# A change to a kernel

A Trainium2 kernel in raw Bass. Each change is traced through the code before it is run; then its result is given, and at the end why.

## The inputs

From the reference program:

~~~python
D_MODEL = 1024
BATCH = 1
SEQ = 128
DEPTH = 4
DEC_BATCH = 1
DEC_SEQ = 512
PAST_LEN = 128
GRID_W = 64
N_MIXERS = 3
N_HEADS = 16
N_KV_HEADS = 4
HEAD_DIM = D_MODEL // N_HEADS
Q_PER_KV = N_HEADS // N_KV_HEADS
QKV_DIM = (N_HEADS + 2 * N_KV_HEADS) * HEAD_DIM
WINDOW = 128
BLOCK = 128
ROPE_THETA = 10000.0
POOL_WINDOWS = (2, 4, 8, 16)
N_POOL_GROUPS = 4
POOL_GROUP_DIM = D_MODEL // N_POOL_GROUPS
N_FFT_GROUPS = 4
FFT_GROUP_DIM = D_MODEL // N_FFT_GROUPS
D_FF = ((8 * D_MODEL // 3 + 127) // 128) * 128
CONV_W = 3
EPS = 1e-6
NEG_INF = -1e30
N_ATTN_LAYERS = (DEPTH + 2) // 3
N_POOL_LAYERS = (DEPTH + 1) // 3
N_FFT_LAYERS = DEPTH // 3
kernel_name = 'hybrid_diffusion_prefix_trunk_step'
_drawn_inputs = setup_inputs
def setup_inputs(seed: int = 0) -> dict:
    key = jax.random.key(seed)
    ks = jax.random.split(key, 24)
    def nrm(k, shape, scale=1.0):
        return jax.random.normal(k, shape, jnp.float32) * scale
    cache_shape = (DEC_BATCH, N_ATTN_LAYERS, PAST_LEN, N_KV_HEADS, HEAD_DIM)
    return {
        'x_prompt': nrm(ks[0], (BATCH, SEQ, D_MODEL)),
        'x_sample': nrm(ks[1], (DEC_BATCH, DEC_SEQ, D_MODEL)),
        'cache_k': nrm(ks[2], cache_shape),
        'cache_v': nrm(ks[3], cache_shape),
        'c': nrm(ks[4], (DEC_BATCH, D_MODEL)),
        'c_ctx': nrm(ks[5], (D_MODEL,)),
        'norm_mix': 1.0 + nrm(ks[6], (DEPTH, D_MODEL), 0.1),
        'norm_ffn': 1.0 + nrm(ks[7], (DEPTH, D_MODEL), 0.1),
        'ada_w': nrm(ks[8], (DEPTH, D_MODEL, 6 * D_MODEL), 0.5 * D_MODEL ** -0.5),
        'ada_b': nrm(ks[9], (DEPTH, 6 * D_MODEL), 0.02),
        'attn_w_qkv': nrm(ks[10], (N_ATTN_LAYERS, D_MODEL, QKV_DIM), D_MODEL ** -0.5),
        'attn_q_norm': 1.0 + nrm(ks[11], (N_ATTN_LAYERS, HEAD_DIM), 0.1),
        'attn_k_norm': 1.0 + nrm(ks[12], (N_ATTN_LAYERS, HEAD_DIM), 0.1),
        'attn_sink': nrm(ks[13], (N_ATTN_LAYERS, N_HEADS)),
        'attn_w_o': nrm(ks[14], (N_ATTN_LAYERS, N_HEADS * HEAD_DIM, D_MODEL), (N_HEADS * HEAD_DIM) ** -0.5),
        'pool_w': nrm(ks[15], (N_POOL_LAYERS, N_POOL_GROUPS, POOL_GROUP_DIM, POOL_GROUP_DIM), POOL_GROUP_DIM ** -0.5),
        'pool_scale': 1.0 + nrm(ks[16], (N_POOL_LAYERS, D_MODEL), 0.1),
        'fnet_w': nrm(ks[17], (N_FFT_LAYERS, D_MODEL, D_MODEL), D_MODEL ** -0.5),
        'ffn_w_in': nrm(ks[18], (DEPTH, D_MODEL, 2 * D_FF), D_MODEL ** -0.5),
        'ffn_conv_w': nrm(ks[19], (DEPTH, CONV_W, 2 * D_FF), CONV_W ** -0.5),
        'ffn_conv_b': nrm(ks[20], (DEPTH, 2 * D_FF), 0.02),
        'ffn_w_out': nrm(ks[21], (DEPTH, D_FF, D_MODEL), D_FF ** -0.5),
    }
def setup_inputs(seed=0):
    import zlib
    import numpy as np
    out = dict(_drawn_inputs(seed))
    spreads = {}
    factors = {'cache_k': 3.174, 'attn_q_norm': 8.0, 'attn_sink': 8.0, 'ffn_conv_b': 5.079}
    for name, (base, spread) in spreads.items():
        noise = np.random.default_rng([zlib.crc32(name.encode()), seed]).standard_normal(out[name].shape)
        drawn = base * np.exp(spread * noise) if base else spread * noise
        out[name] = __import__('jax').numpy.asarray(drawn.astype(out[name].dtype))
    for name, factor in factors.items():
        out[name] = (out[name] * factor).astype(out[name].dtype)
    return out
~~~

## The kernel

This version passes the check below. Parts that the changes do not touch are left out, as marked.

~~~python
from contextlib import ExitStack
import numpy as np
import concourse.bass as bass
from concourse import mybir
F32 = mybir.dt.float32
F32R = mybir.dt.float32r
ALU = mybir.AluOpType
ACT = mybir.ActivationFunctionType
P = 128
D = 1024
KT = D // P
LAT, CTX = 512, 128
LAT0, CTX0 = 1, 514
NT = 644
NH = NT // 2
DEPTH = 4
KINDS = ("attn", "pool", "fnet", "attn")
HD = 64
# ... lines 19 to 21 left out
HALF = FT // 2
# ... lines 23 to 32 left out
MIX_UNITS = {"attn": 20, "pool": 0, "fnet": 8}
FFN_UNITS = 2 * (2 * HALF + KT)
FIRST_CHUNKS = 2 * D // AW
COND_COLS = 62
ROW_COLS = 32
SH0 = NT - 2
# ... lines 39 to 44 stand in the diff
        self.eng, self.sem, self.n, self.off = eng, sem, 0, 0
    def link(self, ins):
        self.n += 1
# ... lines 48 to 54 left out
def build(nc, t):
    with ExitStack() as ctx:
        def sb(name, shape, dt=F32, stack=None):
            return (stack or ctx).enter_context(nc.sbuf_tensor(name, shape, dt))
        def sem(name):
            return ctx.enter_context(nc.semaphore(name))
        x = sb("x", [P, KT, NT])
        h_hi = sb("h_hi", [P, KT, NT], F32R)
        h_lo = sb("h_lo", [P, KT, NT], F32R)
# ... lines 64 to 69 left out
        mods = [sb(f"mods{s}", [P, 48, 2]) for s in range(2)]
        ada_bias = sb("ada_bias", [P, DEPTH, 48, 2])
        gains = sb("gains", [P, DEPTH, 2, KT, 2])
# ... lines 73 to 75 left out
        conv = sb("conv", [P, DEPTH * 2 * FT, 4])
# ... lines 77 to 85 left out
        u_pad = [sb(f"u_pad{s}", [P, NT + 2]) for s in range(2)]
        rstd = sb("rstd", [P, NT])
        rms = sb("rms", [P, 5, 2])
        inv_rms = sb("inv_rms", [P, 5, 2])
        with ExitStack() as a:
            sq = [sb(f"sq{s}", [P, NT], F32, a) for s in range(2)]
            sq_sum = sb("sq_sum", [P, NT], F32, a)
            inv_wide = sb("inv_wide", [P, 5, P], F32, a)
            sb("unused", [P, NT - 5 * P], F32, a)
            xn = [sb(f"xn{s}", [P, NT], F32, a) for s in range(2)]
        with ExitStack() as a:
            conv_out = [sb(f"conv_out{s}", [P, NT], F32, a) for s in range(2)]
            gate_act = sb("gate_act", [P, NT], F32, a)
            prod = sb("prod", [P, NT], F32, a)
            scaled = [sb(f"scaled{s}", [P, NT], F32, a) for s in range(2)]
        with ExitStack() as a:
            sb("unused_attn", [P, 4 * (NT + 4)], F32, a)
            third_prob = sb("prob2", [P, 2, 516], F32, a)
        tmp_store = sb("tmp_store", [P, 6 * (NT + 12)])
        with ExitStack() as a:
            f_hi = sb("f_hi", [P, HALF, NT], F32R, a)
            f_lo = sb("f_lo", [P, HALF, NT], F32R, a)
        with ExitStack() as a:
            qkv = sb("qkv", [P, 12, NT], F32, a)
# ... lines 110 to 120 left out
        with ExitStack() as a:
            z = [sb(f"z{s}", [P, 5 * P], F32, a) for s in range(2)]
            h_whole = sb("h_whole", [P, KT, NT], F32, a)
            sb("unused_pool", [P, 2 * HALF * NT + 16 - 10 * P - KT * NT], F32, a)
# ... lines 125 to 138 left out
        assert stage_store is not None and tmp_store is not None
        ps = ctx.enter_context(nc.psum_tensor("ps", [P, 8, 512], F32))
        INV_LAT, INV_CTX = 4, 5
# ... lines 142 to 146 left out
        x_in = sem("x_in")
        stage_in = sem("stage_in")
        raw_in = [sem(f"raw_in{s}") for s in range(2)]
# ... lines 150 to 155 stand in the diff
        sq_added = sem("sq_added")
        sum_done = sem("sum_done")
        heads_summed = sem("heads_summed")
# ... lines 159 to 168 left out
        xn_made = sem("xn_made")
        hh_made = sem("hh_made")
        hl_made = sem("hl_made")
# ... lines 172 to 199 left out
        pool_done = sem("pool_done")
        pool_taken = sem("pool_taken")
# ... lines 202 to 214 left out
        def sq_base(layer, second):
            return SQ0[layer] + (KT + (10 if KINDS[layer] == "attn" else 0) if second else 0)
        def low_base(layer, second):
            return KT * (2 * layer + second - (layer > 1 or (layer == 1 and second)))
        def rms_base(layer, second):
            return RMS0[layer] + (1 + (10 if KINDS[layer] == "attn" else 0) if second else 0)
        def last_update(layer, second, kk):
            return UNIT0[layer] + (MIX_UNITS[KINDS[layer]] if second else 0) - KT + kk
        def explicit(layer, second):
            return KINDS[layer] in ("pool", "fnet") and not second
# ... lines 225 to 231 left out
        for layer, kind in enumerate(KINDS):
# ... lines 233 to 250 left out
        TOKEN_BLOCKS = [LAT0 + P * n for n in range(LAT // P)] + [CTX0]
# ... lines 252 to 261 left out
        def _(sp):
            def load_unit(u, par, k, src):
                if not isinstance(u, int) or u >= 2:
                    sp.wait_ge(lo_made, u - 1)
                sp.dma_start(w_raw[par][:, 0:k, :], src).then_inc(raw_in[par], 16)
# ... lines 267 to 270 left out
            def load_chunk(c, par, src):
                if not isinstance(c, int) or c >= 2:
                    sp.wait_ge(ada_mm, c - 1)
                sp.dma_start(ada_w[par][:], src).then_inc(ada_in[par], 16)
# ... lines 275 to 295 left out
            for layer, kind in enumerate(KINDS):
                u0 = UNIT0[layer]
                if layer and kind != "pool":
                    load_units(u0, 2)
                    sp.wait_ge(unit_done, u0)
# ... lines 301 to 324 left out
                for half in range(2):
                    ub = u0 + MIX_UNITS[kind] + half * (2 * HALF + KT)
# ... lines 327 to 332 left out
                    with sp.Fori(0, HALF // 2) as i:
                        for n in range(4):
                            load_unit(i * 4 + (ub + n), n % 2, KT, looped(t["w_in"], KT, i * 4 + (up_row + n)))
                            if n % 2 and layer + 1 < DEPTH:
                                if kind == "pool":
# ... lines 338 to 340 left out
                    load_units(ub + 2 * HALF - 2, 2)
                    if layer + 1 < DEPTH:
                        for c in range(c0 + HALF - 1, c0 + HALF + 1):
                            load_chunk(c, c % 2, chunk_rows(c))
                    with sp.Fori(0, KT // 2) as i:
                        for n in range(2):
                            load_unit(i * 2 + (ub + 2 * HALF + n), n, HALF,
                                      looped(t["w_out"], HALF, i * 2 + ((2 * layer + half) * KT + n)))
                    if half and layer + 1 < DEPTH and KINDS[layer + 1] == "pool":
                        sp.wait_ge(ada_mm, NCH * (layer + 2))
                        sp.dma_start(ada_w[0][:], t["w_pool"]).then_inc(w_pool_in, 16)
            for o in range(KT):
                wait_taken(sp, UNIT0[DEPTH] - KT + o)
# ... lines 354 to 356 left out
        def _(pool):
# ... lines 358 to 365 left out
            for hx in (h_hi, h_lo):
                for a0, n in PADS:
                    pool.memset(hx[:, :, a0:a0 + n].bitcast(F32), 0.0).then_inc(setup_done, 1)
            for layer in range(DEPTH):
                for second in (False, True):
# ... lines 371 to 376 left out
                    if KINDS[layer] == "attn" and not second:
# ... lines 378 to 381 left out
                        for w in range(w0, w0 + 40):
# ... lines 383 to 388 left out
                                pool.wait_ge(t_done, 2 * (w - 2))
                            pool.tensor_copy(prob[w % 3][:, :, end:end + 1].rearrange("p h c -> p (h c)"),
# ... lines 391 to 402 stand in the diff
                    b_hi, b_lo = rhs(kk)
                    for n, (w, b) in enumerate(((w_hi, b_hi), (w_hi, b_lo), (w_lo, b_hi))):
                        for hf in range(2):
# ... lines 406 to 412 stand in the diff
                return f_hi[:, kk, :], f_lo[:, kk, :]
            def unit_pair(u, layer, second):
                def tile(s, kk):
                    if kk == 0:
                        pe.wait_ge(lo_made, u + s + 1)
                        if u:
                            wait_taken(pe, u - 2 + s)
                    pe.wait_ge(hl_made, low_base(layer, second) + kk + 1)
                    for n, (w, b) in enumerate(((w_hi, h_hi), (w_hi, h_lo), (w_lo, h_hi))):
                        for hf in range(2):
                            mm = pe.matmul(ps[:, 2 * s + hf, 0:NH], w[s][:, kk, :],
                                           b[:, kk, hf * NH:(hf + 1) * NH],
                                           start=(kk == 0 and n == 0), stop=(kk == KT - 1 and n == 2))
                    if kk == KT - 1:
                        mm.then_inc(unit_done, 1)
                together = 5
                for kk in range(together):
                    tile(0, kk)
                    tile(1, kk)
                sum_squares(layer, second)
                for s in range(2):
                    for kk in range(together, KT):
                        tile(s, kk)
                        if (s, kk) == (1, 5):
                            turn_back(rms_base(layer, second))
            def block_sums(src, sel, cols):
                for tb in range(5):
                    at = TOKEN_BLOCKS[tb]
                    c0 = SUMS.start + 2 * tb
                    mm = pe.matmul(ps[:, INV_CTX, c0:c0 + cols], src[:, at:at + P], sel, start=True, stop=True)
                return mm
            def turn_back(r):
                pe.wait_ge(inv_made, r + 1)
                for tb in range(5):
                    out = ps[:, INV_LAT, tb * P:(tb + 1) * P] if tb < 4 else ps[:, INV_CTX, 0:P]
                    mm = pe.transpose(out, inv_wide[:, tb, :], ident[:])
                mm.then_inc(inv_turned, 1)
            def sum_squares(layer, second):
                m = 2 * layer + second
                pe.wait_ge(sq_added, (KT - 1) * (m + 1))
                if m:
                    pe.wait_ge(rstd_made, m)
                if second and KINDS[layer] == "attn":
                    pe.wait_ge(ol_made, 40 * (layer // 3 + 1))
                block_sums(sq_sum, ones[:], 1).then_inc(sum_done, 1)
# ... lines 458 to 464 left out
            def turn_heads(layer, i):
                turn_back(RMS0[layer] + 1 + i)
            def chunk_turn(c):
                return c // 2 if c < 2 else c // 2 - (FIRST_CHUNKS - 2) // 2
            def ada_multiply(batch, b, par, turn, out=ADA_APART):
# ... lines 470 to 472 left out
                else:
                    weights = ada_w[par]
                    pe.wait_ge(ada_in[par], turn * 16 + 16)
# ... lines 476 to 479 left out
                for r in range(2):
                    for j in range(4):
                        mm = pe.matmul(out[0][32 * j:32 * j + 32, :],
# ... lines 483 to 485 left out
                mm.then_inc(ada_mm, 1)
            def ada_turn(batch, out=ADA_APART):
                pe.wait_ge(ada_row, batch + 1)
                for n in range(CT):
                    mm = pe.matmul(out[1][:, n * ROW_COLS:(n + 1) * ROW_COLS], ada_rows[:, n * P:(n + 1) * P],
                                   pick[:], start=True, stop=True)
                mm.then_inc(ada_col, 1)
# ... lines 493 to 499 left out
            for layer, kind in enumerate(KINDS):
                u0 = UNIT0[layer]
                if explicit(layer, False):
                    sum_squares(layer, False)
# ... lines 504 to 510 stand in the diff
                        if n >= 3:
                            turn_heads(layer, n - 3)
                    sum_heads(layer, 9)
                    for v in range(2):
                        if v or a:
                            pe.wait_ge(v_ready, 2 * a + v)
                        for tb in range(5):
                            at = TOKEN_BLOCKS[tb]
                            mm = pe.transpose(ps[:, 6 + tb // 4, (tb % 4) * P:(tb % 4 + 1) * P],
                                              qkv[:, V0 + v, at:at + P], ident[:])
                        mm.then_inc(v_turned, 1)
# ... lines 522 to 526 left out
                    def scores(w):
# ... lines 528 to 532 left out
                        for hd in range(2):
# ... lines 534 to 538 left out
                            mm = pe.matmul(out[:, lo:hi], q, qkv[rows, K0 + ga, first:first + hi - lo],
                                           start=True, stop=True)
                            if nb < 4:
                                mm = pe.matmul(out[:, 384:512], q, ck[rows, ga, :], start=True, stop=True)
                            mm.then_inc(s_done, 1)
                    def turn(w):
                        nb, _ = WORK[w - w0]
                        for hd in range(2):
# ... lines 547 to 551 left out
                            for b in BLOCKS[nb]:
                                mm = pe.transpose(ps[:, 4 + hd, b * P:(b + 1) * P],
                                                  prob[w % 3][:, hd, b * P:(b + 1) * P], ident[:])
                            mm.then_inc(t_done, 1)
                    def values(w):
# ... lines 557 to 561 left out
                        for b in BLOCKS[nb]:
                            for hd in range(2):
                                kv = slice(HD * (2 * ga + hd), HD * (2 * ga + hd + 1))
                                v = cv[:, kv] if b == 3 else v_tok[:, nb - 1 + b, kv]
                                mm = pe.matmul(out_bank(layer, w)[HD * hd:HD * hd + HD, :], v,
                                               probT[w % 2][hd][:, b * P:(b + 1) * P],
                                               start=(b == BLOCKS[nb][0]), stop=(b == BLOCKS[nb][-1]))
                        mm.then_inc(o_done, 1)
                    scores(w0)
                    for w in range(w0, w0 + 42):
# ... lines 572 to 578 left out
                        if c is not None:
                            ada_multiply(1, c - FIRST_CHUNKS, c % 2, chunk_turn(c), ADA_SHARED)
                        if layer == 0 and w == 36:
# ... lines 582 to 588 stand in the diff
                        pe.wait_ge(w_pool_in, 16)
                        pe.wait_ge(hh_made, KT * 2 * layer + 2 * g + 2)
                        pe.wait_ge(rstd_made, 2 * layer + 1)
                        if n >= 2:
                            pe.wait_ge(z_made, n - 1)
                        for tb in range(5):
                            at = TOKEN_BLOCKS[tb]
                            for kk in range(2):
                                mm = pe.matmul(ps[:, 4 + 2 * par + tb // 4, (tb % 4) * P:(tb % 4 + 1) * P],
                                               h_whole[:, 2 * g + kk, at:at + P], ada_w[0][:, n, kk * P:(kk + 1) * P],
                                               start=(kk == 0), stop=(kk == 1))
                        mm.then_inc(z_done, 1)
                    def pooling(n):
                        par, g = n % 2, n // 2
                        pe.wait_ge(pool_in, 16)
                        pe.wait_ge(z_made, n + 1)
                        if n < 2:
                            wait_taken(pe, u0 - 2 + n)
                        else:
                            pe.wait_ge(pool_taken, n - 1)
                        for tb in range(5):
                            t0, t1 = POOL_SPAN[tb] if tb < 4 else (0, CTX)
                            mm = pe.matmul(ps[:, 2 * par + tb // 4, t0:t1], z[par][:, tb * P:(tb + 1) * P],
                                           pool_tab[:, g, POOL_AT[tb]:POOL_AT[tb] + t1 - t0],
                                           start=(tb in (0, 4)), stop=(tb in (3, 4)), skip_group_check=True)
                        mm.then_inc(pool_done, 1)
# ... lines 615 to 619 left out
                else:
                    pe.wait_ge(tabl_made, 2)
                    for g in range(4):
                        for tb in range(5):
                            e = 7 * g + tb
                            if tb == 0:
                                pe.wait_ge(hl_made, low_base(layer, False) + 2 * g + 2)
# ... lines 627 to 633 left out
                            at = TOKEN_BLOCKS[tb]
                            for kk in range(2):
                                for n, (hx, tab) in enumerate(((h_hi, tab_hi), (h_hi, tab_lo), (h_lo, tab_hi))):
                                    mm = pe.matmul(ps[:, 4 + tb % 4, :], hx[:, 2 * g + kk, at:at + P],
                                                   tab[:, kk, :], start=(kk == 0 and n == 0),
                                                   stop=(kk == 1 and n == 2))
                            mm.then_inc(ft_mm, 1)
# ... lines 641 to 644 left out
                        for c in range(2):
# ... lines 646 to 656 left out
                            for part in range(2):
                                col = part * 256 + c * P
                                mm = pe.matmul(ps[:, 2 * c + 1, 0:CTX], ab_ctx[:, col:col + P],
                                               ctx_tab[:, part * P:part * P + P], start=(part == 0),
                                               stop=(part == 1))
# ... lines 662 to 675 stand in the diff
                    batch = 2 + 2 * layer + half
                    if not last:
                        ada_multiply(batch, 0, 0, chunk_turn(c0))
                    if last:
                        with pe.Fori(0, HALF // 2) as i:
                            for n in range(4):
                                u = ub + 2 + n
                                unit(i * 4 + u, n % 2, KT, h_tiles, None, i * 2 + u // 2)
                    else:
                        for n in range(2, 2 * HALF):
                            unit(ub + n, n % 2, KT, h_tiles, None, (ub + n) // 2)
# ... lines 687 to 693 left out
                    unit(ub + 2 * HALF, 0, HALF, f_tiles, gated, (ub + 2 * HALF) // 2)
                    if not last:
                        ada_turn(batch)
                    unit(ub + 2 * HALF + 1, 1, HALF, f_tiles, None, (ub + 2 * HALF) // 2)
                    with pe.Fori(0, KT // 2 - 1) as i:
                        for n in range(2):
                            u = i * 2 + (ub + 2 * HALF + 2 + n)
                            unit(u, n, HALF, f_tiles, None, i + (ub + 2 * HALF + 2) // 2)
        @block.scalar
        def _(act):
            def split_hi(u, par, k, turn):
                if not isinstance(u, int) or u >= 2:
                    act.wait_ge(unit_done, u - 1)
                act.wait_ge(raw_in[par], turn * 16 + 16)
                act.activation(w_hi[par][:, 0:k, :], w_raw[par][:, 0:k, :], ACT.Copy).then_inc(hi_made, 1)
# ... lines 709 to 711 left out
            def square_free(layer, second, kk):
# ... lines 713 to 718 left out
                elif m:
                    act.wait_ge(sq_added, (KT - 1) * m)
                    if second and KINDS[layer] == "attn":
# ... lines 722 to 725 left out
            def square_tile(layer, second, kk):
                if layer == 0 and not second:
                    act.wait_ge(x_in, 16)
                elif KINDS[layer] == "pool" and second:
                    act.wait_ge(pool_taken, kk + 1)
# ... lines 731 to 741 left out
            def gained(layer, second, tiles):
                m = 2 * layer + second
                shift = 24 if second else 0
# ... lines 745 to 751 stand in the diff
                    op.then_inc(hh_made, 1)
            def norm(layer, second, first=0):
                m = 2 * layer + second
                if not explicit(layer, second):
                    gained(layer, second, range(first, KT))
                root(rms_base(layer, second), sum_done, m + 1, 1.0 / D, 1)
            def shifted(layer, tiles):
                md = mods[layer % 2]
                for kk in tiles:
                    act.wait_ge(xn_made, KT * (layer - 1) + kk + 1)
                    for at, n, cnd in STREAMS:
                        dst = h_whole if KINDS[layer] == "pool" else h_hi
                        op = act.activation(dst[:, kk, at:at + n], xn[kk % 2][:, at:at + n], ACT.Identity,
                                            bias=md[:, kk, cnd:cnd + 1])
                    op.then_inc(hh_made, 1)
            def high_tables(rows):
                for n in rows:
                    act.wait_ge(tab_in[0 if n < 4 else 1], 16)
                    act.activation(tab_hi[:, n, :], tab_raw[:, (n + 6) % 10, :], ACT.Copy).then_inc(tabh_made, 1)
# ... lines 771 to 774 left out
                square_tile(0, False, kk)
                if kk >= KT - 2:
                    split_hi(kk - KT + 2, kk - KT + 2, units[0][0], 0)
# ... lines 778 to 784 stand in the diff
                        i = n - K0
                        if i >= 1:
                            root(RMS0[layer] + i, heads_summed, 10 * a + i, 1.0 / HD, 2)
                        split_next(u0 + n)
                        wait_taken(act, u0 + n)
# ... lines 790 to 793 left out
                        for at, nn, cnd in JOINED:
                            src, bias = scaled[n % 2][:, at:at + nn], scaled[n % 2][:, SH0 + cnd:SH0 + cnd + 1]
                            if i >= 0:
                                op = act.activation(sq[i % 2][:, at:at + nn], src, ACT.Square, bias=bias)
                                if cnd:
                                    op.then_inc(sq_made, 1)
                            op = act.activation(qkv[:, n, at:at + nn], src, ACT.Identity, bias=bias)
# ... lines 801 to 814 left out
                    def turned(w):
# ... lines 816 to 819 left out
                        for hd in range(2):
                            act.wait_ge(t_done, 2 * w + hd + 1)
                            act.activation(probT[w % 2][hd][:, b0:b1], ps[:, 4 + hd, b0:b1],
                                           ACT.Copy).then_inc(pt_made, 1)
                    def out_hi(w):
                        nb, tile = WORK[w - w0]
                        act.wait_ge(o_done, w + 1)
                        act.activation(h_hi[:, tile, TOKEN_BLOCKS[nb]:TOKEN_BLOCKS[nb] + P],
                                       out_bank(layer, w), ACT.Copy).then_inc(oh_made, 1)
# ... lines 829 to 835 left out
                if kind == "pool":
                    shifted(layer, range(4))
                    for g in range(4):
                        for n in (2 * g, 2 * g + 1):
# ... lines 840 to 842 left out
                            act.activation(z[n % 2][:], z_product(n % 2), ACT.Copy).then_inc(z_made, 1)
                        if g < 2:
# ... lines 845 to 851 stand in the diff
                    act.wait_ge(tabl_made, 10)
                    for g in range(4):
                        for tb in range(5):
                            act.wait_ge(ft_mm, 7 * g + tb + 1)
                            act.activation(ab_hi[:, tb, :] if tb < 4 else ab_ctx[:], ps[:, 4 + tb % 4, :],
                                           ACT.Copy).then_inc(fth_made, 1)
                        for c in range(2):
                            act.wait_ge(ft_mm, 7 * g + 5 + c + 1)
                            act.activation(h_hi[:, 2 * g + c, LAT0:LAT0 + LAT], ps[:, 2 * c, :], ACT.Copy)
                            act.activation(h_hi[:, 2 * g + c, CTX0:CTX0 + CTX], ps[:, 2 * c + 1, 0:CTX],
                                           ACT.Copy).then_inc(fth_made, 1)
                        if g < 2:
                            shifted(layer, (2 * g + 4, 2 * g + 5))
# ... lines 865 to 875 stand in the diff
                    act.wait_ge(taken[par], half_u + 1)
                    act.wait_ge(conv_done, v + 1)
                    act.wait_ge(prod_made, pair + 1)
                    for at, n, cnd in STREAMS:
                        op = act.activation(u_pad[par][:, at + 1:at + 1 + n], scaled[par][:, at:at + n],
                                            ACT.Identity, bias=scaled[par][:, SH0 + cnd:SH0 + cnd + 1])
# ... lines 882 to 884 left out
                    act.activation(conv_out[par][:], u_pad[par][:, 1:NT + 1], ACT.Identity,
# ... lines 886 to 888 left out
                    if par == 0:
                        act.wait_ge(conv_done, v + 3)
                        act.activation(gate_act[:], conv_out[0][:], ACT.Silu).then_inc(silu_made, 1)
                for half in range(2):
                    ub = u0 + MIX_UNITS[kind] + half * (2 * HALF + KT)
                    v0 = (2 * layer + half) * 2 * HALF
                    with act.Fori(0, HALF // 2) as i:
                        for n in range(4):
                            up_step(i * 4 + (ub + n), n % 2, i * 2 + (ub + n) // 2,
                                    i * 2 + (v0 + n) // 2, i * 4 + (v0 + n), KT)
                    for n in range(2 * HALF - 2, 2 * HALF):
                        up_step(ub + n, n % 2, (ub + n) // 2, (v0 + n) // 2, v0 + n, HALF)
                    ud = ub + 2 * HALF
                    if half == 0 or layer + 1 == DEPTH:
# ... lines 903 to 907 left out
                    else:
# ... lines 909 to 911 left out
                        with act.Fori(0, KT // 2 - 2) as i:
                            for n in range(2):
                                act.wait_ge(taken[n], i + (ud + 2) // 2 + 1)
                                act.wait_ge(sq_added, i * 2 + ((KT - 1) * 2 * (layer + 1) + n))
                                split_hi(i * 2 + (ud + n + 4), n, HALF, i + (ud + 4) // 2)
                                act.activation(sq[n][:], x[:, bass.ds(i * 2 + (2 + n), 1), :].rearrange(
# ... lines 918 to 924 stand in the diff
                    act.wait_ge(unit_done, UNIT0[layer + 1])
                    high_tables(range(4))
        @block.vector
        def _(dve):
            own = Chain(dve, dve_own)
            def split_lo(u, par, k):
                dve.wait_ge(hi_made, u + 1)
                dve.tensor_tensor(w_lo[par][:, 0:k, :], w_raw[par][:, 0:k, :], w_hi[par][:, 0:k, :].bitcast(F32),
                                  ALU.subtract).then_inc(lo_made, 1)
# ... lines 934 to 941 left out
            def ada_add(batch, layer, c0, n_chunks, out=ADA_APART):
# ... lines 943 to 945 left out
                dve.tensor_tensor(mods[layer % 2][:, tiles, :].rearrange("p (b n) c -> p b n c", n=CT), cols,
# ... lines 947 to 957 left out
            def gain(layer, second):
                m = 2 * layer + second
                md = mods[layer % 2]
                dve.wait_ge(ada_done, m + 1 if layer == 0 else 2 * layer + 1 + second)
                sc = 32 if second else 8
                dve.scalar_tensor_tensor(gain_now[:], md[:, sc:sc + KT, :], 1.0,
                                         gains[:, layer, int(second), :, :], ALU.add, ALU.mult).then_inc(gain_made, 1)
                dve.wait_ge(gain_made, m + 1)
                if KINDS[layer] == "pool" and not second:
                    own.link(dve.tensor_tensor(pool_gate[:], md[:, 16:16 + KT, :], pool_scale[:], ALU.mult))
            def gained_low(layer, second, tiles):
                m = 2 * layer + second
# ... lines 970 to 978 stand in the diff
                                                      h_hi[:, kk, at:at + n].bitcast(F32),
                                                      ALU.mult, ALU.subtract)
                    op.then_inc(hl_made, 1)
            def norm(layer, second, first=0):
                m = 2 * layer + second
                r = rms_base(layer, second)
                if first == 0:
                    gain(layer, second)
                if m == 0:
                    dve.wait_ge(x_in, 16)
                if not explicit(layer, second):
                    gained_low(layer, second, range(first, KT))
                invert(r, 1)
                dve.wait_ge(inv_turned, r + 1)
                dve.tensor_copy(rstd[:, LAT0:LAT0 + LAT], ps[:, INV_LAT, :])
                dve.tensor_copy(rstd[:, CTX0:CTX0 + CTX], ps[:, INV_CTX, 0:CTX]).then_inc(rstd_made, 1)
                dve.wait_ge(rstd_made, m + 1)
            def normed_tiles(layer, tiles):
                base, md = KT * 2 * layer, mods[layer % 2]
                for kk in tiles:
                    if kk >= 2:
                        if KINDS[layer] == "pool":
                            dve.wait_ge(hh_made, base + kk - 1)
                        else:
                            dve.wait_ge(hl_made, low_base(layer, False) + kk - 1)
                    for at, n, cnd in STREAMS:
                        op = dve.scalar_tensor_tensor(xn[kk % 2][:, at:at + n], x[:, kk, at:at + n],
                                                      gain_now[:, kk, cnd:cnd + 1], rstd[:, at:at + n],
                                                      ALU.mult, ALU.mult)
                    op.then_inc(xn_made, 1)
                if KINDS[layer] == "pool":
                    return
                for kk in tiles:
                    dve.wait_ge(hh_made, base + kk + 1)
                    dve.wait_ge(xn_made, KT * (layer - 1) + kk + 1)
                    for at, n, cnd in STREAMS:
                        op = dve.scalar_tensor_tensor(h_lo[:, kk, at:at + n], xn[kk % 2][:, at:at + n],
                                                      md[:, kk, cnd:cnd + 1],
                                                      h_hi[:, kk, at:at + n].bitcast(F32), ALU.add, ALU.subtract)
                    op.then_inc(hl_made, 1)
            def rescale(u, par):
                dve.wait_ge(unit_done, u + 1)
                dve.tensor_tensor(halves(scaled[par][:]), product(par), halves(rstd[:]),
                                  ALU.mult).then_inc(taken[par], 1)
            def update(u, par, o, gate):
                dve.wait_ge(unit_done, u + 1)
                for at, n, bank, col, cnd in ((1, NH - 1, 0, 1, 0), (NH, LAT + 1 - NH, 1, 0, 0),
                                              (CTX0, CTX, 1, CTX0 - NH, 1)):
                    if isinstance(o, int):
                        xt, gt = x[:, o, at:at + n], gate[:, o, cnd:cnd + 1]
                    else:
                        xt = x[:, bass.ds(o, 1), at:at + n].rearrange("p a n -> p (a n)")
                        gt = gate[:, bass.ds(o, 1), cnd]
                    op = dve.scalar_tensor_tensor(xt, ps[:, 2 * par + bank, col:col + n], gt, xt,
                                                  ALU.mult, ALU.add)
                op.then_inc(taken[par], 1)
# ... lines 1035 to 1041 left out
            for layer, kind in enumerate(KINDS):
                u0 = UNIT0[layer]
                def split_tables(rows):
                    for n in rows:
                        dve.wait_ge(tabh_made, n + 1)
                        dve.tensor_tensor(tab_lo[:, n, :], tab_raw[:, (n + 6) % 10, :], tab_hi[:, n, :].bitcast(F32),
# ... lines 1048 to 1054 stand in the diff
                if kind == "fnet":
                    split_tables(range(4, 10))
                gate = pool_gate if kind == "pool" else mods[layer % 2][:, 16:16 + KT, :]
                if kind == "attn":
# ... lines 1059 to 1077 left out
                    for n in range(12):
# ... lines 1079 to 1082 left out
                        rescale(u0 + n, n % 2)
                        split_next(u0 + n)
# ... lines 1085 to 1121 left out
                    def out_lo(w):
# ... lines 1123 to 1125 left out
                        dve.tensor_tensor(h_lo[:, tile, cols], out_bank(layer, w),
                                          h_hi[:, tile, cols].bitcast(F32), ALU.subtract).then_inc(ol_made, 1)
# ... lines 1128 to 1135 left out
                            ada_copy(1, NCH, ADA_SHARED)
                        if layer == 0 and w == 37:
                            ada_add(1, 0, FIRST_CHUNKS, NCH - FIRST_CHUNKS, ADA_SHARED)
# ... lines 1139 to 1149 stand in the diff
                        for g in range(4):
                            for tb in range(4):
                                dve.wait_ge(fth_made, 7 * g + tb + 1)
                                dve.tensor_tensor(ab_lo[:, tb, :], ps[:, 4 + tb % 4, :],
                                                  ab_hi[:, tb, :].bitcast(F32), ALU.subtract).then_inc(ftl_made, 1)
                            for c in range(2):
                                dve.wait_ge(fth_made, 7 * g + 5 + c + 1)
                                for at, n, cnd in STREAMS:
                                    op = dve.tensor_tensor(h_lo[:, 2 * g + c, at:at + n],
                                                           ps[:, 2 * c + cnd, 0:n],
                                                           h_hi[:, 2 * g + c, at:at + n].bitcast(F32), ALU.subtract)
                                op.then_inc(ftl_made, 1)
# ... lines 1162 to 1177 stand in the diff
                                    op = dve.scalar_tensor_tensor(x[:, n, at:at + m], ps[:, 2 * (n % 2) + cnd, 0:m],
# ... lines 1179 to 1185 stand in the diff
                    dve.wait_ge(out_sent, 32 * (layer // 3 + 1))
                def up_step(u, par, v, pair, tile, k_next, batch=None):
                    isint = isinstance(v, int)
                    cw = (lambda n: conv[:, v, n:n + 1]) if isint else (lambda n: conv[:, bass.ds(v, 1), n])
                    rescale(u, par)
                    split_lo(u + 2, par, k_next)
                    dve.wait_ge(conv_init, v + 1)
                    own.link(dve.scalar_tensor_tensor(conv_out[par][:], u_pad[par][:, 0:NT], cw(0),
                                                      conv_out[par][:], ALU.mult, ALU.add))
                    dve.scalar_tensor_tensor(conv_out[par][:], u_pad[par][:, 2:NT + 2], cw(2), conv_out[par][:],
                                             ALU.mult, ALU.add).then_inc(conv_done, 1)
                    if par == 1:
# ... lines 1198 to 1207 left out
                        dve.tensor_tensor(fl, prod[:], fh.bitcast(F32), ALU.subtract).then_inc(fl_made, 1)
                        if batch is not None:
                            ada_copy(batch, (batch + 1) * (NCH // 2))
                for half in range(2):
                    ub = u0 + MIX_UNITS[kind] + half * (2 * HALF + KT)
                    v0 = (2 * layer + half) * 2 * HALF
                    batch = 2 + 2 * layer + half
                    with dve.Fori(0, HALF // 2) as i:
                        own.enter(i, 6)
                        for n in range(4):
                            up_step(i * 4 + (ub + n), n % 2, i * 4 + (v0 + n), i * 2 + (v0 + n) // 2,
                                    i * 2 + n // 2, KT)
                    own.leave(HALF // 2)
                    for n in range(2 * HALF - 2, 2 * HALF):
                        up_step(ub + n, n % 2, v0 + n, (v0 + n) // 2, n // 2, HALF, None if last else batch)
                    ud = ub + 2 * HALF
# ... lines 1224 to 1228 left out
                    with dve.Fori(0, KT // 2 - 2) as i:
                        for n in range(2):
                            update(i * 2 + (ud + 2 + n), n, i * 2 + (2 + n), gate)
# ... lines 1232 to 1242 stand in the diff
    p = np.arange(P)
    tok = np.arange(LAT)
    d = p % HD
# ... lines 1246 to 1282 left out
def lay_out(i):
    def token_columns(lat, ctx_rows):
        out = np.zeros((P, KT, NT), np.float32)
        for rows, at in ((lat, LAT0), (ctx_rows, CTX0)):
            out[:, :, at:at + len(rows)] = rows.T.reshape(KT, P, len(rows)).transpose(1, 0, 2)
# ... lines 1288 to 1347 left out
~~~

## The check

Each version is built for the chip and then run in the instruction-level simulator with its race detector on. The run must end, and the outputs must be finite and agree with the reference within bounds. A version can fail by a data race, a semaphore race, a deadlock, NaN or inf, wrong values, a read of memory that it has not written, or a refusal by the build. The simulator fills memory that was never written with NaN and refuses most reads of bytes that still belong to an earlier tile. The race detector takes semaphore waits and drains, with what follows from them, as order. Queue order serves between TensorE's matmuls and transposes, except in the row-tile case below; on another engine it does not order a compute instruction's write after an earlier compute instruction's read, whatever the distance. It also counts as data races, when nothing orders them, two engines on one PSUM bank and 32-partition quadrant, reads included; two matmuls from different row tiles of one tiling mode into one bank and quadrant; and two Pool instructions in which different Q7 cores both read or both write the same 16 partitions, the cores being counted from each operand's start partition. A wait on an engine's compute instruction covers its earlier compute instructions. Most reads of SBUF or PSUM bytes last written under another tensor's name are refused, padding included.

## Change 1, to the kernel above

~~~diff
--- before.py
+++ after.py
@@ -39,6 +39,7 @@
 UNIT0 = [sum(MIX_UNITS[k] + FFN_UNITS for k in KINDS[:i]) for i in range(DEPTH + 1)]
 SQ0 = [sum(2 * KT + (10 if k == "attn" else 0) for k in KINDS[:i]) for i in range(DEPTH)]
 RMS0 = [sum(2 + (10 if k == "attn" else 0) for k in KINDS[:i]) for i in range(DEPTH)]
+HFREE0 = [(KT - 1) * sum(k != "pool" for k in KINDS[:i]) for i in range(DEPTH)]
 STREAMS = ((LAT0, LAT, 0), (CTX0, CTX, 1))
 class Chain:
     def __init__(self, eng, sem):
@@ -150,6 +151,7 @@
         hi_made = sem("hi_made")
         lo_made = sem("lo_made")
         unit_done = sem("unit_done")
+        h_free = sem("h_free")
         taken = [sem(f"taken{s}") for s in range(2)]
         setup_done = sem("setup_done")
         sq_made = sem("sq_made")
@@ -391,12 +393,12 @@
                                              sink_col[:, a, head:head + 5:4]).then_inc(sink_put, 1)
         @block.tensor
         def _(pe):
-            def unit(u, par, k, rhs, ready=None, prior=None, middle=None):
+            def unit(u, par, k, rhs, ready=None, prior=None, middle=None, at=None, frees=False):
                 pe.wait_ge(lo_made, u + 1)
                 if prior is None or not isinstance(prior, int) or prior > 0:
                     pe.wait_ge(taken[par], prior)
                 for kk in range(k):
-                    if middle and kk == k // 2:
+                    if middle and kk == (k // 2 if at is None else at):
                         middle()
                     if ready:
                         ready(kk)
@@ -406,7 +408,18 @@
                             mm = pe.matmul(ps[:, 2 * par + hf, 0:NH], w[par][:, kk, :],
                                            b[:, hf * NH:(hf + 1) * NH],
                                            start=(kk == 0 and n == 0), stop=(kk == k - 1 and n == 2))
+                    if frees and kk < k - 1:
+                        mm.then_inc(h_free, 1)
                 mm.then_inc(unit_done, 1)
+            def first_units(u, layer, second):
+                def made(kk):
+                    pe.wait_ge(hl_made, low_base(layer, second) + kk + 1)
+                if KINDS[layer] == "pool":
+                    pe.wait_ge(pool_taken, KT - 1)
+                unit(u, 0, KT, h_tiles, made, u // 2, lambda: sum_squares(layer, second), 6)
+                if KINDS[layer] == "pool":
+                    pe.wait_ge(pool_taken, KT)
+                unit(u + 1, 1, KT, h_tiles, None, u // 2, lambda: turn_back(rms_base(layer, second)), 3)
             def h_tiles(kk):
                 return h_hi[:, kk, :], h_lo[:, kk, :]
             def f_tiles(kk):
@@ -504,7 +517,10 @@
                     turn_back(rms_base(layer, False))
                 if kind == "attn":
                     a = layer // 3
-                    unit_pair(u0, layer, False)
+                    if layer:
+                        first_units(u0, layer, False)
+                    else:
+                        unit_pair(u0, layer, False)
                     for n in range(2, 12):
                         unit(u0 + n, n % 2, KT, h_tiles, None, (u0 + n) // 2,
                              (lambda: sum_heads(layer, n - 3)) if n >= 3 else None)
@@ -582,7 +598,7 @@
                             ada_turn(1, ADA_SHARED)
                     pe.wait_ge(ol_made, 40 * (a + 1))
                     for n in range(12, 20):
-                        unit(u0 + n, n % 2, KT, h_tiles, None, (u0 + n) // 2)
+                        unit(u0 + n, n % 2, KT, h_tiles, None, (u0 + n) // 2, frees=(n == 19))
                 elif kind == "pool":
                     def group_product(n):
                         par, g = n % 2, n // 2
@@ -662,14 +678,14 @@
                             mm.then_inc(ft_mm, 1)
                     pe.wait_ge(ftl_made, 24)
                     for n in range(KT):
-                        unit(u0 + n, n % 2, KT, h_tiles, None, (u0 + n) // 2)
+                        unit(u0 + n, n % 2, KT, h_tiles, None, (u0 + n) // 2, frees=(n == KT - 1))
                 last = layer + 1 == DEPTH
                 for half in range(2):
                     ub = u0 + MIX_UNITS[kind] + half * (2 * HALF + KT)
                     c0 = NCH * (layer + 1) + half * NCH // 2
                     fl0 = (2 * layer + half) * HALF
                     if half == 0:
-                        unit_pair(ub, layer, True)
+                        first_units(ub, layer, True)
                     else:
                         unit(ub, 0, KT, h_tiles, None, ub // 2)
                         unit(ub + 1, 1, KT, h_tiles, None, ub // 2)
@@ -745,7 +761,12 @@
                 for kk in tiles:
                     if kk == 0:
                         act.wait_ge(gain_made, m + 1)
-                        act.activation(h_hi[:, :, SH0:NT], mods[layer % 2][:, shift:shift + KT, :], ACT.Copy)
+                    if second and KINDS[layer] != "pool":
+                        if kk < KT - 1:
+                            act.wait_ge(h_free, HFREE0[layer] + kk + 1)
+                        else:
+                            act.wait_ge(unit_done, UNIT0[layer] + MIX_UNITS[KINDS[layer]])
+                    act.activation(h_hi[:, kk, SH0:NT], mods[layer % 2][:, shift + kk, :], ACT.Copy)
                     for at, n, cnd in STREAMS:
                         op = act.activation(h_hi[:, kk, at:at + n], x[:, kk, at:at + n], ACT.Identity,
                                             scale=gain_now[:, kk, cnd:cnd + 1])
@@ -778,7 +799,7 @@
             act.wait_ge(const_in, 16 * len(CONSTS))
             for layer, kind in enumerate(KINDS):
                 u0 = UNIT0[layer]
-                norm(layer, False, 1 if layer and not explicit(layer, False) else 0)
+                norm(layer, False, KT - 1 if layer and not explicit(layer, False) else 0)
                 if kind == "attn":
                     a = layer // 3
                     for n in range(12):
@@ -845,7 +866,9 @@
                             shifted(layer, (2 * g + 4, 2 * g + 5))
                         for n in (2 * g, 2 * g + 1):
                             square_tile(layer, True, n)
-                    norm(layer, True)
+                        if g:
+                            gained(layer, True, (2 * g - 2, 2 * g - 1))
+                    norm(layer, True, KT - 2)
                 if kind == "fnet":
                     shifted(layer, range(4))
                     high_tables(range(4, 10))
@@ -865,11 +888,10 @@
                 if kind != "pool":
                     for n in range(KT):
                         if n == KT - 1:
-                            act.wait_ge(unit_done, u0 + MIX_UNITS[kind])
-                            gained(layer, True, (0,))
+                            gained(layer, True, range(KT - 1))
                         split_next(u0 + MIX_UNITS[kind] - KT + n)
                         square_tile(layer, True, n)
-                    norm(layer, True, 1)
+                    norm(layer, True, KT - 1)
                 def up_step(u, par, half_u, pair, v, k_next):
                     isint = isinstance(v, int)
                     split_hi(u + 2, par, k_next, half_u + 1)
@@ -918,7 +940,7 @@
                                     "p a n -> p (a n)"), ACT.Square).then_inc(sq_made, 1)
                         for n in range(KT - 2, KT):
                             if n == KT - 1 and not explicit(layer + 1, False):
-                                gained(layer + 1, False, (0,))
+                                gained(layer + 1, False, range(KT - 1))
                             split_next(ud + n)
                             square_tile(layer + 1, False, n)
                 if layer + 1 < DEPTH and KINDS[layer + 1] == "fnet":
@@ -970,9 +992,8 @@
                 shift = 24 if second else 0
                 for kk in tiles:
                     dve.wait_ge(hh_made, KT * m + kk + 1)
-                    if kk == 0:
-                        dve.tensor_tensor(h_lo[:, :, SH0:NT], mods[layer % 2][:, shift:shift + KT, :],
-                                          h_hi[:, :, SH0:NT].bitcast(F32), ALU.subtract)
+                    dve.tensor_tensor(h_lo[:, kk, SH0:NT], mods[layer % 2][:, shift + kk, :],
+                                      h_hi[:, kk, SH0:NT].bitcast(F32), ALU.subtract)
                     for at, n, cnd in STREAMS:
                         op = dve.scalar_tensor_tensor(h_lo[:, kk, at:at + n], x[:, kk, at:at + n],
                                                       gain_now[:, kk, cnd:cnd + 1],
@@ -1048,7 +1069,7 @@
                                           ALU.subtract).then_inc(tabl_made, 1)
                 if kind == "fnet":
                     split_tables(range(4))
-                norm(layer, False, 1 if layer and not explicit(layer, False) else 0)
+                norm(layer, False, KT - 1 if layer and not explicit(layer, False) else 0)
                 if kind in ("pool", "fnet"):
                     normed_tiles(layer, (0, 1))
                     normed_tiles(layer, (2, 3))
@@ -1139,11 +1160,11 @@
                     if layer == 0:
                         dve.wait_ge(ada_done, 2)
                     for n in range(12, 20):
+                        if n == 18:
+                            gain(layer, True)
                         if n == 19:
-                            gain(layer, True)
+                            gained_low(layer, True, range(KT - 1))
                         update(u0 + n, n % 2, n - 12, gate)
-                        if n == 19:
-                            gained_low(layer, True, (0,))
                         split_next(u0 + n)
                 else:
                     if kind == "fnet":
@@ -1162,16 +1183,21 @@
                             if g < 2:
                                 normed_tiles(layer, (2 * g + 4, 2 * g + 5))
                         for n in range(KT):
+                            if n == KT - 2:
+                                gain(layer, True)
                             if n == KT - 1:
-                                gain(layer, True)
+                                gained_low(layer, True, range(KT - 1))
                             update(u0 + n, n % 2, n, gate)
-                            if n == KT - 1:
-                                gained_low(layer, True, (0,))
                             split_next(u0 + n)
                     else:
                         for g in range(4):
                             if g < 2:
                                 normed_tiles(layer, (2 * g + 4, 2 * g + 5))
+                            if g == 1:
+                                dve.wait_ge(xn_made, KT * layer)
+                                gain(layer, True)
+                            if g >= 2:
+                                gained_low(layer, True, (2 * g - 4, 2 * g - 3))
                             for n in (2 * g, 2 * g + 1):
                                 dve.wait_ge(pool_done, n + 1)
                                 for at, m, cnd in STREAMS:
@@ -1179,7 +1205,8 @@
                                                                   gate[:, n, cnd:cnd + 1], x[:, n, at:at + m],
                                                                   ALU.mult, ALU.add)
                                 op.then_inc(pool_taken, 1)
-                norm(layer, True, 0 if kind == "pool" else 1)
+                        gained_low(layer, True, (KT - 4, KT - 3))
+                norm(layer, True, KT - 2 if kind == "pool" else KT - 1)
                 gate = mods[layer % 2][:, 40:40 + KT, :]
                 last = layer + 1 == DEPTH
                 if kind == "attn":
@@ -1232,11 +1259,11 @@
                             split_lo(i * 2 + (ud + 4 + n), n, HALF)
                     early = half and not last and not explicit(layer + 1, False)
                     for n in range(KT - 2, KT):
+                        if early and n == KT - 2:
+                            gain(layer + 1, False)
                         if early and n == KT - 1:
-                            gain(layer + 1, False)
+                            gained_low(layer + 1, False, range(KT - 1))
                         update(ud + n, n % 2, n, gate)
-                        if early and n == KT - 1:
-                            gained_low(layer + 1, False, (0,))
                         split_next(ud + n)
 def shape_constants():
     f = np.float32
~~~

### Trace

1. Hunks in diff order.
- `HFREE0`: a per-layer base; new semaphore `h_free`.
- PE `unit`: gains `at` and `frees`, with `mm.then_inc(h_free, 1)` after each kk < k-1.
- `first_units` replaces `unit_pair`, except at layer 0 first norm. It uses banks 0-3, `pool_taken`, `hl_made`, bank 5 sums and banks 4-5 turns.
- `frees` on attn unit 19 and fnet unit 7.
- ACT `gained`: waits `h_free` or `unit_done`, and writes the two `SH0:NT` columns per tile.
- ACT callers: seven tiles early; pool gains tiles by pairs.
- DVE `gained_low`: shift columns per tile. Callers mirror ACT, and `gain` moves one update earlier, or to g == 1 for pool.

2. `h_free` counts. KINDS is attn, pool, fnet, attn, so `HFREE0` = [0, 7, 7, 14]. Layer 0 n=19 has k=8, so kk 0..6 give 7 increments. Pool gives none, layer 2 reaches 14, and layer 3 reaches 21. ACT waits for HFREE0+kk+1: 1..7, 8..14, 15..21. Tile 7 waits `unit_done` at UNIT0+MIX, which unit 19 (or 7) supplies. Only PE increments `h_free`, in order. kk = 7 carries only the `unit_done` increment. The counts match.

3. Is h_hi/h_lo overwritten while unit 19 still reads it? The increment sits on n=2, hf=1 of kk, after the h_lo matmuls (n=1) of the same kk. PE matmuls complete in program order (the Trainium skill, TensorE page), and a wait covers earlier ones. ACT writes `h_hi[:, kk, ...]`, shift columns included, only after that wait. DVE writes h_lo[kk] after `hh_made >= KT*m+kk+1`, which follows it. Units 12..18 precede on PE. The old write to all tiles' shift columns would have hit unreleased tiles; the new one names kk only. Closed.

4. Does ACT read x tiles 0..6 too early at n == 7? `square_tile(layer, True, 6)` has already run on ACT and reads x[:, 6]. Its non-pool wait is in left-out lines, but the square needs the updated tile itself. DVE's `gained_low(range(KT-1))` now directly follows update(u0+18), which writes x tile 6, with only a split between. Queue order alone is not a fence on VectorE. But `dve.wait_ge(hh_made, KT*m+7)` comes from ACT after that tile's update was waited for, so the chain returns to DVE. Closed under the square's wait.

5. Deadlock around attn n = 19, with layer 0 numbers. DVE stands in `gained_low` for kk=0..6 before update(19). It needs ACT's `gained`, which needs `h_free` 1..7 from PE unit 19. PE needs `lo_made >= 20` (made by split_next(17), since split_next(u) serves u+2, as `split_hi(u + 2, ...)` shows in up_step) and `taken[1] >= 9`, meaning updates 1..17 odd. Both are behind DVE. ACT reaches `gained` after split_next(18) and square 6; these need unit 18 and update(18), also done. After that, ACT split_next(19) splits unit 21 once unit 19 is done. No cycle. Fnet has the same shape with units u0+5..u0+7.

6. `first_units(20, 0, True)`. Tiles 0..5 need `hl_made` low_base+6, satisfied before update(19). At kk=6 `middle()` runs before `ready(6)`: it needs `sq_added >= 7*(m+1)`, hence square 7, hence update(19), which DVE issues without needing this unit. Then hl 7 is ready. hl 8 comes from norm(…, 7) on both engines, ahead of `root` and `invert`. Unit 21 needs `lo_made` 22, which DVE's split_next(19) makes before norm. At kk=3 turn_back waits for inv, which needs sum_done from unit 20, already issued. DVE waits for `inv_turned` before any rescale, and PE does not need that rescale here. No cycle.

7. Banks of those units. Unit 20 writes banks 0,1 after `taken[0] >= 10` (update 18) while DVE reads banks 2,3 in update(19). Unit 21 waits `taken[1] >= 10` (update 19). u is even because MIX_UNITS and FFN_UNITS are even, so u//2 serves both. For pool, banks 0,1 were last read for n=6, giving `pool_taken >= 7`; banks 2,3 for n=7, giving 8. Sums in bank 5 follow z_made 7 (pooling(6)), so ACT's read of products there is over. For fnet, `ftl_made` 24 = 4*(4+2) covers the ft banks. Closed.

8. Pool pairs, counting hh_made. ACT g=0 shifts 4,5; g=1 shifts 6,7, then `gained(0,1)`. All eight shifted increments (16..24) come before gained's 25.., and DVE waits for 8*3+kk+1 = 25... Correct. x tiles 0,1 are behind `pool_taken` waits of squares up to 3. ACT g=1 needs `gain_made` 4; DVE calls `gain` at g=1 before updates 2,3. DVE g=2 waits hh 25,26, made by ACT at g=1 after pool_taken 4: available. DVE g=3 takes 2,3 (ACT g=2, pool_taken 6). After the loop it takes 4,5 (ACT g=3, pool_taken 8). norm(KT-2) takes 6,7. Each tile once, no cycle.

9. Does the early `gain` in pool overwrite gain_now under its readers? Readers are DVE's `normed_tiles`, all eight issued by g=1, and `dve.wait_ge(xn_made, KT*layer)` = 8 is exactly their total. ACT's `shifted` reads xn and mods, not gain_now. pool_gate is rewritten only when not second. For attn n=18 and fnet n=6, old readers lie behind hl_made waits on PE, reached by DVE through unit_done. Closed.

10. h_hi in the pool layer has no h_free wait. group_product reads h_whole, not h_hi; the last h_hi readers are layer 0's up units, and ACT has since waited for later unit_done values. low_base(1, True) = 8*(3-1) = 16, the true hl count. Closed.

11. Layer 2 into 3. `early` and ACT's `not explicit(3, False)` agree. gain(3, False) wants `ada_done` 7, the first half of layer 3's mods (batch 6), one half earlier; shift 0 and scale 8 belong to that part. Squares of x tiles 2..5 wait on printed `taken` values, and tile 6 at n=KT-2. DVE: gained_low(0..6), then update(ud+7); ACT's gained does not wait for unit ud+7. The following norms start at 7, so `gain` (first == 0) is not repeated. gain_made m+1 = 7 then meets one increment per norm. At u0, first_units sums wait for rstd_made 6. Fine.

12. Aliases in tmp_store. sq_sum shares bytes with gate_act and inv_wide with prod. The sums are now read inside unit u and the turn inside unit u+1. Silu and prod come only after the DVE norm and both units are done. scaled is written by rescale after inv_turned. No new overlap. Operand shapes `[:, kk, SH0:NT]` and `mods[:, shift+kk, :]` are both [128, 2] in SBUF, legal for ACT and DVE.

13. Weighing: no fault found. Riskiest is the overwrite of h_hi/h_lo tiles while the last mixer unit runs, closed by `act.wait_ge(h_free, HFREE0[layer] + kk + 1)` and the following hh_made wait. Residual doubt lies in left-out waits of square_tile and square_free. The forecast is a pass.

Verdict before the run: it passes the check (chance of passing: 88 in 100).

### Result

The version passed the check. It also gave the right result on a Trainium2 chip.

## Why change 1 passed

A near version failed with a data race:

~~~text
PsumBankConflict: PSUM bank conflict (core 0): DVE READ(ps) and the earlier PE WRITE(ps) both use PSUM bank 0, partitions 0-31, and nothing orders them: the earlier instruction is PE instruction #5413 and engine DVE is only synchronized with PE instructions through #5399.
Prior Instruction I-6986 :  PE Matmult out=[dt.float32@ps_set:[[4096, 128], [1, 322]]] in=[dt.float32r@h_lo_set+644:[[5152, 128], [1, 322]], dt.float32r@w_hi0_set+128:[[1408, 128], [1, 128]]] start_tensor_calc=False stop_tensor_calc=False tile_size=(128, 128) tile_position=(0, 0) 
[cut]
~~~

From that version to this one:

~~~diff
--- before.py
+++ after.py
@@ -415,5 +415,9 @@
                 def made(kk):
                     pe.wait_ge(hl_made, low_base(layer, second) + kk + 1)
+                if KINDS[layer] == "pool":
+                    pe.wait_ge(pool_taken, KT - 1)
                 unit(u, 0, KT, h_tiles, made, u // 2, lambda: sum_squares(layer, second), 6)
+                if KINDS[layer] == "pool":
+                    pe.wait_ge(pool_taken, KT)
                 unit(u + 1, 1, KT, h_tiles, None, u // 2, lambda: turn_back(rms_base(layer, second)), 3)
             def h_tiles(kk):
~~~

The easiest place to break is the pool layer's change from pooling to the up units. `pooling(n)` writes banks 0 and 1 for even n and banks 2 and 3 for odd n, and DVE reads them in its update of `x`. `first_units(ub, layer, True)` writes the same four banks.

`taken[0] >= u // 2` gives no cover there: the pool update increments `pool_taken`. The `hl_made` waits no longer cover it either. `gained_low(layer, True, (2 * g - 4, 2 * g - 3))` releases tiles 0 to 3 before the update of n=6. `pooling(7)` waits only for `pool_taken` 6, so the reads of n=6 and n=7 are still open when PE goes on.

The near version shows this. Its matmul reads `h_lo_set+644` and `w_hi0_set+128`, which is unit u, kk=1, `hf` 0, writing bank 0. The reader is DVE, known to be ordered only through PE #5399, before #5413. The message does not name the update; it is likely n=6.

`pe.wait_ge(pool_taken, KT - 1)` waits for 7, so n=6 is read. `pe.wait_ge(pool_taken, KT)` waits for 8 before unit u+1 takes banks 2 and 3. The rule, two engines on one bank and quadrant need an order, is in the message and on the Trainium skill's PSUM page.

The trace in hindsight. The forecast was right. Step 7 decided it: banks 0,1 "last read for n=6, giving `pool_taken >= 7`", banks 2,3 for n=7 giving 8; the near run confirms that risk.

Step 8 is false in "all eight shifted increments (16..24)": the base is 8*2 = 16, so they are 17..24; its conclusion stands. Step 5 is false in "meaning updates 1..17 odd": 1 to 11 odd are rescales, and 13, 15, 17 are updates; the nine increments of `taken[1]` are right. Step 12 is false in "both units are done" for Silu: it needs the DVE norm and unit u's convolution, not the end of unit u+1. The sums in `sq_sum` are read inside unit u, so its conclusion stands.

Steps 4, 10 and 11 leaned partly on left-out lines of `square_tile`, `split_next` or other waits. The pass settles those doubts, and the chip run gave the right result.

To carry over. When tiles are released early so that a consumer can start before the last updates, check that the consumer's output banks are free by the semaphore of the engine that still reads them, since the input waits no longer imply it.
